# A change to a kernel

A Trainium2 kernel in Tile for eight cores. Each change is traced through the code before it is run; then its result is given, and at the end why.

## The inputs

From the reference program:

~~~python
D_MODEL = 2048
BATCH = 1
SEQ = 512
DEPTH = 1
CHUNK = 64
QBLOCK = 128
FOX_HEADS = 16
FOX_HEAD_DIM = 64
FOX_WIDTH = FOX_HEADS * FOX_HEAD_DIM
MLA_HEADS = 8
MLA_NOPE_DIM = 128
MLA_ROPE_DIM = 64
MLA_V_DIM = 128
MLA_Q_LORA = 512
MLA_KV_LORA = 256
MLA_QK_DIM = MLA_NOPE_DIM + MLA_ROPE_DIM
MLA_WIDTH = MLA_HEADS * MLA_V_DIM
ROPE_THETA = 10000.0
D_FF = 4 * D_MODEL
LN_EPS = 1e-5
RMS_EPS = 1e-6
N_ADA = 6
IN_SPLITS = (3 * FOX_WIDTH, FOX_HEADS, MLA_Q_LORA, MLA_KV_LORA, MLA_ROPE_DIM, D_MODEL, D_MODEL)
D_IN = sum(IN_SPLITS)
kernel_name = 'hybrid_fox_mla_sqrelu_block'
_drawn_inputs = setup_float32
def setup_float32(seed: int = 0) -> dict:
    key = jax.random.key(0)
    ks = jax.random.split(key, 24)
    beta = (8.0 * DEPTH) ** -0.25
    f32 = jnp.float32
    def nrm(k, shape, fan_in, mult=1.0):
        return jax.random.normal(k, shape, f32) * (fan_in ** -0.5) * mult
    def gain(k, shape):
        return 1.0 + 0.02 * jax.random.normal(k, shape, f32)
    def bias(k, shape):
        return 0.02 * jax.random.normal(k, shape, f32)
    return {
        'x': jax.random.normal(ks[0], (BATCH, SEQ, D_MODEL), f32),
        'c': jax.random.normal(ks[1], (BATCH, D_MODEL), f32),
        'w_ada': nrm(ks[2], (DEPTH, D_MODEL, N_ADA * D_MODEL), D_MODEL),
        'b_ada': bias(ks[3], (DEPTH, N_ADA * D_MODEL)),
        'w_in': nrm(ks[4], (DEPTH, D_MODEL, D_IN), D_MODEL),
        'b_forget': jax.random.uniform(ks[5], (DEPTH, FOX_HEADS), f32, minval=1.0, maxval=5.0),
        'g_q_norm': gain(ks[6], (DEPTH, MLA_Q_LORA)),
        'w_q_up': nrm(ks[7], (DEPTH, MLA_Q_LORA, MLA_HEADS * MLA_QK_DIM), MLA_Q_LORA),
        'g_kv_norm': gain(ks[8], (DEPTH, MLA_KV_LORA)),
        'w_kv_up': nrm(ks[9], (DEPTH, MLA_KV_LORA, MLA_HEADS * (MLA_NOPE_DIM + MLA_V_DIM)), MLA_KV_LORA),
        'w_branch_fox': nrm(ks[10], (DEPTH, FOX_WIDTH, D_MODEL), FOX_WIDTH),
        'w_branch_mla': nrm(ks[11], (DEPTH, MLA_WIDTH, D_MODEL), MLA_WIDTH),
        'w_out': nrm(ks[12], (DEPTH, D_MODEL, D_MODEL), D_MODEL, beta),
        'ln1_g': gain(ks[13], (DEPTH, D_MODEL)),
        'ln1_b': bias(ks[14], (DEPTH, D_MODEL)),
        'w_mlp_up': nrm(ks[15], (DEPTH, D_MODEL, D_FF), D_MODEL),
        'w_mlp_down': nrm(ks[16], (DEPTH, D_FF, D_MODEL), D_FF, beta),
        'ln2_g': gain(ks[17], (DEPTH, D_MODEL)),
        'ln2_b': bias(ks[18], (DEPTH, D_MODEL)),
    }
def setup_float32(seed=0):
    import zlib
    import numpy as np
    out = dict(_drawn_inputs(seed))
    spreads = {}
    factors = {'g_q_norm': 8.0,
     'w_q_up': 3.512,
     'g_kv_norm': 8.0,
     'ln1_g': 2.758,
     'ln1_b': 2.81,
     'ln2_g': 2.83,
     'ln2_b': 2.843}
    for name, (base, spread) in spreads.items():
        noise = np.random.default_rng([zlib.crc32(name.encode()), seed]).standard_normal(out[name].shape)
        drawn = base * np.exp(spread * noise) if base else spread * noise
        out[name] = __import__('jax').numpy.asarray(drawn.astype(out[name].dtype))
    for name, factor in factors.items():
        out[name] = (out[name] * factor).astype(out[name].dtype)
    return out
def setup_inputs():
    return {k: jnp.asarray(v).astype(jnp.bfloat16) for k, v in setup_float32(0).items()}
~~~

## The kernel

This version passes the check below.

~~~python
import math
import numpy as np
import ml_dtypes
from concourse import bass, mybir
F32 = mybir.dt.float32
BF = mybir.dt.bfloat16
ACT = mybir.ActivationFunctionType
ALU = mybir.AluOpType
AX = mybir.AxisListType
GROUPS = [list(range(8))]
ALL = ("core_a", "core_b", "hbm")
P = 128
D = 2048
S = 512
ALPHA = 2.0 ** 0.25
LN_EPS = 1e-5
RMS_EPS = 1e-6
CW = 106
MLA_SCALE = 192.0 ** -0.5
def input_shard_spec():
    return {
        "x": (None, None, ALL),
        "w_q_up": (None, None, ALL),
        "w_kv_up": (None, None, ALL),
        "w_branch_fox": (None, None, ALL),
        "w_branch_mla": (None, None, ALL),
        "w_out": (None, None, ALL),
        "w_mlp_up": (None, None, ALL),
        "w_mlp_down": (None, ALL, None),
        "ln1_g": (None, ALL),
        "ln1_b": (None, ALL),
        "ln2_g": (None, ALL),
        "ln2_b": (None, ALL),
    }
def _const_tables():
    bf = ml_dtypes.bfloat16
    ident = np.eye(P, dtype=np.float32)
    q = np.arange(P)[:, None]
    k = np.arange(P)[None, :]
    mask_f = np.where(k <= q, 0.0, -1e30)
    mask_m = np.where(k // 64 <= q // 64, 0.0, -1e30)
    g = CW * np.arange(8)[:, None] + np.arange(P)[None, :]
    valid = np.arange(P)[None, :] < CW
    isq = ((g >= 16) & (g < 528) & valid).astype(np.float32)
    iskv = ((g >= 528) & (g < 784) & valid).astype(np.float32)
    mats = [ident, mask_f, mask_m]
    selrot = np.zeros((P, P), np.float32)
    for i in range(64):
        p = 528 + 256 + i - 7 * CW
        selrot[p, i] = 1.0
        if i >= 32:
            selrot[p, 64 + i - 32] = -1.0
        else:
            selrot[p, 64 + i + 32] = 1.0
    fold = np.tile(np.eye(64, dtype=np.float32), (2, 2))
    mats += [selrot, fold]
    pos = np.arange(S, dtype=np.float32)
    inv = (10000.0 ** (-np.arange(0, 64, 2, dtype=np.float32) / 64)).astype(np.float32)
    ang = inv[:, None] * pos[None, :]
    cos = np.concatenate([np.cos(ang)] * 2, 0)
    sin = np.concatenate([np.sin(ang)] * 2, 0)
    return (
        np.ascontiguousarray(np.stack(mats, 1)).astype(bf),
        np.concatenate([cos, sin], 0).astype(bf),
        np.eye(16, dtype=np.float32),
        np.ascontiguousarray(np.stack([isq.T, iskv.T], 2)[:CW]).astype(bf),
        np.ones((8 * CW,), bf),
    )
def kernel(tc, ins, outs):
    nc = tc.nc
    mats_np, tabs_np, eye16_np, own_np, one_np = _const_tables()
    mats_d = nc.inline_tensor(mats_np, name="mats")
    tabs_d = nc.inline_tensor(tabs_np, name="tabs")
    eye_d = nc.inline_tensor(eye16_np, name="eye16")
    own_d = nc.inline_tensor(own_np, name="own")
    one_d = nc.inline_tensor(one_np, name="onevec")
    gcat = nc.dram_tensor("gcat", [8 * CW], BF)
    out = outs[0]
    with tc.sbuf_pool(name="main", bufs=1) as MP, tc.psum_pool(name="ps", bufs=1) as PS:
        def ring(shape, dtype, name):
            return MP.tile(shape, dtype, name=name, tag="w", bufs=20)
        def vring(shape, dtype, name):
            return MP.tile(shape, dtype, name=name, tag="v", bufs=7)
        def gbuf(name):
            return MP.tile([P, 8, 512], BF, name=name, tag="g8", bufs=4)
        def t(shape, dtype, name, bufs=1, tag=None):
            return MP.tile(shape, dtype, name=name, tag=tag or name, bufs=bufs)
        def f2(shape, dtype, name):
            return MP.tile(shape, dtype, name=name, tag="f2", bufs=8)
        def psA(shape, dtype=F32, name="psa"):
            return PS.tile(shape, dtype, name=name, tag="A", bufs=4)
        def psS(shape, dtype=F32, name="pss"):
            return PS.tile(shape, dtype, name=name, tag="S", bufs=2)
        def psT(shape, dtype=BF, name="pst"):
            return PS.tile(shape, dtype, name=name, tag="T", bufs=2)
        def exchange(dst, src, stream=None, **kw):
            with tc.collective(replica_groups=GROUPS, shared_outs=[dst], sems=1, stream=stream) as cc:
                (recv,) = cc.sems
                inc = cc.remote_dma_broadcast_einops(dst, src, remote_sem=recv, **kw)
                cc.wait_inc(recv, inc, acquire=[dst])
        mm = nc.tensor.matmul
        V = nc.vector
        A = nc.scalar
        GP = nc.gpsimd
        EN = mybir.EngineType
        A.preload_act_table_set("natural_log_exp_and_others")
        pid = nc.sync.partition_id()
        paced = []
        def wload(dst, src, eng=None):
            d = (eng or nc.sync).dma_start(out=dst, in_=src)
            depth = 4 if len(paced) < 5 else 3 if len(paced) < 12 else 2
            if len(paced) >= depth:
                tc.add_manual_dep(d.ins, paced[-depth].ins.name,
                                  mybir.DependencyInfo(mybir.DependencyClass.Sync, mybir.DependencyReason.DATA), reason="paced load")
            paced.append(d)
            return d
        def load_ada(v):
            tiles = []
            src = ins["w_ada"][0, :, bass.ds(pid * 256 + v * D, 256)].rearrange("(p k) c -> p k c", k=16)
            for h in range(2):
                a = ring([P, 8, 256], BF, f"ada{v}_{h}")
                wload(a[:], src[:, 8 * h:8 * h + 8, :])
                tiles.append(a)
            return tiles
        held = {}
        def hold(name, inst):
            tc.add_manual_dep(held[name].ins, inst.ins.name,
                              mybir.DependencyInfo(mybir.DependencyClass.Sync, mybir.DependencyReason.DATA), reason="exchanges first")
        def load_win(col, width, name):
            wt = ring([P, 16, width], BF, name)
            held[name] = wload(wt[:], ins["w_in"][0, :, bass.ds(col, width)].rearrange("(k p) c -> p k c", p=P))
            return wt
        ada = {}
        ms_region = tc.manual_schedule(engines={EN.SP, EN.PE, EN.DVE, EN.Activation})
        ms_region.__enter__()
        mats = t([P, 5, P], BF, "mats_sb")
        A.dma_start(out=mats[:, 0:1, :], in_=mats_d[:, 0:1, :])
        ident = mats[:, 0, :]
        xo = t([P, 4, 256], BF, "xo")
        A.dma_start(out=xo[:], in_=ins["x"][0].rearrange("(b p) d -> p b d", p=P))
        cT = t([P, 16], BF, "cT")
        A.dma_start(out=cT[:], in_=ins["c"][0, :].rearrange("(p k) -> p k", p=P))
        rows = t([8, 256], BF, "rows")
        GP.dma_start(out=gcat[0:16], in_=one_d[0:16])
        GP.dma_start(out=gcat[784:848], in_=one_d[784:848])
        GP.dma_start(out=gcat[16:528], in_=ins["g_q_norm"][0, :])
        GP.dma_start(out=gcat[528:784], in_=ins["g_kv_norm"][0, :])
        ada[1] = load_ada(1)
        nc.sync.dma_start(out=rows[0:6, :], in_=ins["b_ada"][0].rearrange("(v d) -> v d", v=6)[:, bass.ds(pid * 256, 256)])
        nc.sync.dma_start(out=rows[6:7, :], in_=ins["ln1_g"][:, :])
        nc.sync.dma_start(out=rows[7:8, :], in_=ins["ln1_b"][:, :])
        wc = load_win(pid * CW + 3072, CW, "wc")
        bfor = t([16, 1], BF, "bfor")
        nc.sync.dma_start(out=bfor[:], in_=ins["b_forget"][0, :].unsqueeze(1))
        own = t([CW, 1, 2], BF, "own")
        nc.sync.dma_start(out=own[:], in_=own_d[:, bass.ds(pid, 1), :])
        gown = t([CW, 1], BF, "gown")
        nc.sync.dma_start(out=gown[:], in_=gcat[bass.ds(pid * CW, CW)].unsqueeze(1))
        onehot = t([P, 2], F32, "onehot")
        nc.sync.dma_start(out=onehot[64:80, :], in_=eye_d[:, bass.ds(pid * 2, 2)])
        nc.sync.dma_start(out=onehot[96:112, :], in_=eye_d[:, bass.ds(pid * 2, 2)])
        whi = vring([P, 16, CW], BF, "whi")
        wlo = vring([P, 16, CW], BF, "wlo")
        wk = load_win(pid * P + 1024, P, "wk")
        ada[0] = load_ada(0)
        wq = load_win(pid * P, P, "wq")
        wv = load_win(pid * P + 2048, P, "wv")
        nc.sync.dma_start(out=mats[:, 1:5, :], in_=mats_d[:, 1:5, :])
        ones_bf = t([P, P], BF, "ones_bf")
        V.memset(ones_bf[:], 1.0)
        epsc = t([P, 4], F32, "epsc")
        V.memset(epsc[:, 0:2], 0.0)
        V.memset(epsc[:, 2:4], LN_EPS / ALPHA ** 2 * D / 8)
        ones_row = f2([P, S], F32, "ones_row")
        V.memset(ones_row[:], 1.0)
        qa = [t([112, S], BF, f"qa{h}") for h in range(2)]
        ka = [t([112, S], BF, f"ka{h}") for h in range(2)]
        for h in range(2):
            GP.memset(qa[h][64:96, :], 0.0)
            GP.memset(ka[h][64:96, :], 0.0)
        wqu = t([P, 5, 256], BF, "wqu")
        wkv = t([P, 4, 256], BF, "wkv")
        GP.memset(wqu[:, 0, :], 0.0)
        GP.memset(wkv[:, 0, :], 0.0)
        GP.memset(wkv[:, 3, :], 0.0)
        th = t([P, 16], F32, "th")
        A.activation(th[:], cT[:], ACT.Exp, scale=-1.0)
        sc = t([P, 16], F32, "sc")
        V.tensor_scalar(out=sc[:], in0=th[:], scalar1=1e30, scalar2=1.0, op0=ALU.min, op1=ALU.add)
        V.reciprocal(sc[:], sc[:])
        V.tensor_tensor(out=sc[:], in0=sc[:], in1=cT[:], op=ALU.mult)
        scb = t([P, 16, 2], BF, "scb")
        V.tensor_copy(scb[:, :, 0], sc[:])
        V.tensor_tensor(out=scb[:, :, 1], in0=sc[:], in1=scb[:, :, 0], op=ALU.subtract)
        xt = t([P, 2, S], BF, "xt")
        xps = []
        for j in range(2):
            xp = psT([P, S], BF, "xp")
            for b in range(4):
                nc.tensor.transpose(out=xp[:, b * P:(b + 1) * P], in_=xo[:, b, j * P:(j + 1) * P], identity=ident)
            xps.append(xp)
        def mod_mm(vs):
            ps = psS([P, len(vs), 2, 2], F32, "modp")
            for i, v in enumerate(vs):
                for j in range(2):
                    for k in range(16):
                        mm(ps[:, i, j, :], ada[v][k // 8][:, k % 8, j * P:(j + 1) * P], scb[:, k, :], start=k == 0, stop=k == 15)
            return ps
        def mod_sum(ps, vs, name):
            sums = t([P, len(vs), 2], F32, name)
            V.tensor_reduce(out=sums[:], in_=ps[:], axis=AX.X, op=ALU.add)
            return sums
        def mod_cols(vs, name):
            return mod_sum(mod_mm(vs), vs, name)
        warm = psA([P, S], name="warm")
        def keep_warm(n):
            for i in range(n):
                mm(warm[:], ident, xo[:, 0:2, :].rearrange("p b d -> p (b d)"), start=True, stop=True)
        keep_warm(4)
        def send_mod(v, name):
            mps = mod_cols((v,), f"mod{v}")
            ms = t([P, 2], F32, f"ms{v}")
            last = V.scalar_tensor_tensor(out=ms[:], in0=mps[:, 0, :], scalar=float(v), in1=vec[:, :, v], op0=ALU.add, op1=ALU.add)
            g = t([P, 8, 2], F32, f"mg{v}")
            exchange(g[:], ms[:], stream="st", repeat="R p f -> S p R f")
            return g, last
        vps = psS([P, 2, 8], BF, "vps")
        for j in range(2):
            nc.tensor.transpose(out=vps[:, j, :], in_=rows[:, j * P:(j + 1) * P], identity=mats[0:8, 0, 0:8])
        vec = t([P, 2, 8], F32, "vec")
        V.tensor_copy(vec[:], vps[:])
        mgs, last = send_mod(1, "scale")
        xT = [gbuf(f"xT{j}") for j in range(2)]
        for i, (j, ts) in enumerate([(0, slice(0, 256)), (0, slice(256, S)), (1, slice(0, S))]):
            last = V.tensor_copy(xt[:, j, ts], xps[j][:, ts])
            exchange(xT[j][:, :, ts], xt[:, j, ts], stream=("h0", "h1", "d0")[i], repeat="R p f -> S p R f")
        hold("wk", last)
        keep_warm(7)
        pcs = [psA([P, 256], name="pc") for _ in range(2)]
        DTS = [2 * r + j for j in range(2) for r in range(8)]
        def c_part(j, h):
            for q in range(2):
                for e, w in enumerate((whi, wlo)):
                    for r in range(4 * q, 4 * q + 4):
                        dt = 2 * r + j
                        mm(pcs[h][0:CW, :], w[:, dt, :], xT[j][:, r, 256 * h:256 * h + 256], start=e + dt == 0, stop=e == 1 and dt == 15)
        uT = [vring([P, 4, S], BF, f"uT{j}") for j in range(4)]
        def U(dt):
            return uT[2 * (dt % 2) + dt // 8][:, dt // 2 % 4, :]
        def make_u(j):
            for r in range(8):
                dt = 2 * r + j
                s1 = mgs[:, r, j:j + 1]
                s2 = mgh[:, r, j:j + 1]
                if r % 3 < 2 and r < 7:
                    V.tensor_scalar(out=U(dt), in0=xT[j][:, r, :], scalar1=s1, scalar2=s2, op0=ALU.mult, op1=ALU.add)
                else:
                    A.activation(U(dt), xT[j][:, r, :], ACT.Identity, bias=s2, scale=s1)
        wss = {}
        def scale_w(w, name, quads=((0, 0), (0, 1), (1, 0), (1, 1)), act=()):
            if name not in wss:
                wss[name] = ring([P, 16, P], BF, name)
            for j, q in quads:
                ds4 = slice(8 * q + j, 8 * q + 8, 2)
                if (j, q) in act:
                    for r in range(4 * q, 4 * q + 4):
                        A.activation(wss[name][:, 2 * r + j, :], w[:, 2 * r + j, :], ACT.Copy, scale=mgs[:, r, j:j + 1])
                else:
                    V.tensor_tensor(out=wss[name][:, ds4, :], in0=w[:, ds4, :],
                                    in1=mgs[:, 4 * q:4 * q + 4, j:j + 1].broadcast_to([P, 4, P]), op=ALU.mult)
        def kq_part(p, name, a=0, b=16):
            for i in range(a, b):
                dt = DTS[i]
                mm(p[:], wss[name][:, dt, :], xT[dt % 2][:, dt // 2, :], start=i == 0, stop=i == 15)
        def shift_bias(w, n, name):
            bp = psS([P, 2], F32, name + "p")
            for dt in range(16):
                mm(bp[0:n, :], w[:, dt, :], shl[:, dt // 2, dt % 2, :], start=dt == 0, stop=dt == 15)
            b = t([n, 1], F32, name)
            V.tensor_reduce(out=b[:], in_=bp[0:n, :], axis=AX.X, op=ALU.add)
            return b
        def w_hi(j, r):
            A.activation(whi[:, 2 * r + j, :], wc[:, 2 * r + j, :], ACT.Copy, scale=mgs[:, r, j:j + 1])
        def w_lo(j, r):
            dt = 2 * r + j
            V.scalar_tensor_tensor(out=wlo[:, dt, :], in0=wc[:, dt, :], scalar=mgs[:, r, j:j + 1], in1=whi[:, dt, :],
                                   op0=ALU.mult, op1=ALU.subtract)
        V.tensor_tensor(out=whi[:, 0:8:2, :], in0=wc[:, 0:8:2, :], in1=mgs[:, 0:4, 0:1].broadcast_to([P, 4, CW]), op=ALU.mult)
        for j in range(2):
            for r in range(8):
                if j or r > 3:
                    w_hi(j, r)
                w_lo(j, r)
        gof = t([CW, 1], F32, "gof")
        V.tensor_copy(gof[:], gown[:])
        for j in range(2):
            for h in range(2):
                c_part(j, h)
        scale_w(wk, "wks")
        pk = psA([P, S], name="pk")
        kq_part(pk, "wks", 0, 8)
        mgh, last = send_mod(0, "shift")
        kq_part(pk, "wks", 8, 16)
        shl = t([P, 8, 2, 2], BF, "shl")
        V.tensor_copy(shl[:, :, :, 0], mgh[:])
        V.tensor_tensor(out=shl[:, :, :, 1], in0=mgh[:], in1=shl[:, :, :, 0], op=ALU.subtract)
        scale_w(wq, "wqs", ((0, 0), (0, 1)), ((0, 1),))
        cb = shift_bias(wc, CW, "cb")
        cv = f2([CW, S], F32, "cv")
        chi = t([CW, S], BF, "cs")
        csq = f2([CW, S], BF, "csq")
        for h in range(2):
            hs = slice(256 * h, 256 * h + 256)
            V.tensor_scalar(out=cv[:, hs], in0=pcs[h][0:CW, :], scalar1=cb[:], scalar2=gof[:], op0=ALU.add, op1=ALU.mult)
            chi_op = A.copy(chi[:, hs], cv[:, hs])
        for h in range(2):
            hs = slice(256 * h, 256 * h + 256)
            A.activation(csq[:, hs], pcs[h][0:CW, :], ACT.Square, bias=cb[:])
        cgh = gbuf("cgh")
        cgl = gbuf("cgl")
        exchange(cgh[0:CW], chi[:], stream="h0", repeat="R p f -> S p R f")
        scale_w(wq, "wqs", ((1, 0), (1, 1)))
        kb = shift_bias(wk, P, "kb")
        pq = psA([P, S], name="pq")
        kq_part(pq, "wqs")
        rsp = psS([P, 4, 2], F32, "rsp")
        for b in range(4):
            mm(rsp[:, b, :], csq[:, b * P:(b + 1) * P], own[:, 0, :], start=True, stop=True)
        scale_w(wv, "wvs")
        rss = t([P, 8], F32, "rss")
        V.tensor_copy(rss[:], rsp[:].rearrange("p a b -> p (a b)"))
        rsg = t([P, 8, 8], F32, "rsg")
        exchange(rsg[:], rss[:], stream="st", repeat="R p f -> S p R f")
        qb = shift_bias(wq, P, "qb")
        V.tensor_scalar(out=qb[:], in0=qb[:], scalar1=0.125, scalar2=None, op0=ALU.mult)
        pv = psA([P, 4, P], name="pv")
        for b in range(4):
            for i, dt in enumerate(DTS):
                mm(pv[:, b, :], xT[dt % 2][:, dt // 2, b * P:(b + 1) * P], wss["wvs"][:, dt, :], start=i == 0, stop=i == 15)
        make_u(0)
        FG = slice(64, 80)
        nbf = t([16, 1], F32, "nbf")
        V.tensor_scalar(out=nbf[:], in0=bfor[:], scalar1=-1.0, scalar2=None, op0=ALU.mult)
        fy = f2([P, S], F32, "fy")
        V.tensor_scalar(out=fy[FG], in0=cgh[0:16, 0, :], scalar1=-1.0, scalar2=nbf[:], op0=ALU.mult, op1=ALU.add)
        fa = f2([P, S], F32, "fa")
        A.activation(fa[FG], fy[FG], ACT.Abs)
        A.activation(fa[FG], fa[FG], ACT.Exp, scale=-1.0)
        A.activation(fa[FG], fa[FG], ACT.Ln, bias=1.0)
        for h in range(2):
            V.tensor_scalar(out=ka[h][0:64, :], in0=pk[64 * h:64 * h + 64, :], scalar1=kb[64 * h:64 * h + 64, :], scalar2=None, op0=ALU.add)
        for h in range(2):
            A.activation(qa[h][0:64, :], pq[64 * h:64 * h + 64, :], ACT.Identity, bias=qb[64 * h:64 * h + 64, :], scale=0.125)
        make_u(1)
        V.scalar_tensor_tensor(out=fa[FG], in0=fy[FG], scalar=0.0, in1=fa[FG], op0=ALU.max, op1=ALU.add)
        fc = f2([P, S], F32, "fc")
        V.tensor_tensor_scan(out=fc[FG], data0=ones_row[FG], data1=fa[FG], initial=0.0, op0=ALU.mult, op1=ALU.add)
        V.tensor_copy(ka[0][FG, :], fc[FG])
        V.tensor_tensor(out=ka[0][96:112, :], in0=fc[FG], in1=ka[0][FG, :], op=ALU.subtract)
        V.tensor_copy(ka[1][FG, :], ka[0][FG, :])
        V.tensor_copy(ka[1][96:112, :], ka[0][96:112, :])
        clo = t([CW, S], BF, "rkv")
        V.tensor_tensor(out=clo[:], in0=cv[:], in1=chi[:], op=ALU.subtract)
        exchange(cgl[0:CW], clo[:], stream="h1", repeat="R p f -> S p R f")
        vb = shift_bias(wv, P, "vb")
        vf = t([P, 4, P], BF, "vf")
        V.tensor_copy(vf[:], pv[:])
        for h in range(2):
            for base in (64, 96):
                GP.tensor_copy(qa[h][base:base + 16, :], onehot[base:base + 16, h:h + 1].broadcast_to([16, S]))
        wg = []
        for s in range(2):
            src = ins["w_in"][0, :, bass.ds(pid * 256 + 3920 + s * D, 256)].rearrange("(k p) c -> p k c", p=P)
            for h in range(2):
                w = ring([P, 8, 256], BF, f"wg{s}_{h}")
                held[f"wg{s}_{h}"] = wload(w[:], src[:, 8 * h:8 * h + 8, :])
                wg.append(w)
            if s == 0:
                hold("wg0_0", chi_op)
                nc.sync.dma_start(out=wqu[16:CW, 0, 0:192], in_=ins["w_q_up"][0, 0:90, :])
                nc.sync.dma_start(out=wqu[0:CW, 1:4, 0:192], in_=ins["w_q_up"][0, 90:408, :].rearrange("(r p) c -> p r c", p=CW))
                nc.sync.dma_start(out=wqu[0:104, 4, 0:192], in_=ins["w_q_up"][0, 408:512, :])
                nc.sync.dma_start(out=wkv[104:CW, 0, :], in_=ins["w_kv_up"][0, 0:2, :])
                nc.sync.dma_start(out=wkv[0:CW, 1:3, :], in_=ins["w_kv_up"][0, 2:214, :].rearrange("(r p) c -> p r c", p=CW))
                nc.sync.dma_start(out=wkv[0:42, 3, :], in_=ins["w_kv_up"][0, 214:256, :])
                tabs = t([P, S], BF, "tabs_sb")
                nc.sync.dma_start(out=tabs[:], in_=tabs_d[:])
        bc4 = t([P, 4, 256], BF, "bc4")
        for i, nme in enumerate(("ln1_g", "ln1_b", "ln2_g", "ln2_b")):
            nc.sync.dma_start(out=bc4[:, i, :], in_=ins[nme][0, :].partition_broadcast(P))
        wbr = []
        for nme in ("w_branch_fox", "w_branch_mla"):
            w = ring([P, 8, 256], BF, nme)
            wload(w[:], ins[nme][0].rearrange("(k p) c -> p k c", p=P))
            wbr.append(w)
        wo = []
        for h in range(2):
            w = ring([P, 8, 256], BF, f"wo{h}")
            wload(w[:], ins["w_out"][0, h * 1024:(h + 1) * 1024, :].rearrange("(k p) c -> p k c", p=P))
            wo.append(w)
        for v in (2, 4, 3, 5):
            ada[v] = load_ada(v)
        w1 = []
        for h in range(8):
            w = ring([P, 2, 1024], BF, f"w1_{h}")
            held[f"w1_{h}"] = wload(w[:], ins["w_mlp_up"][0, h * 256:(h + 1) * 256, :].rearrange("(k p) c -> p k c", p=P))
            w1.append(w)
        w2 = []
        for h in range(8):
            w = ring([P, D], BF, f"w2_{h}")
            held[f"w2_{h}"] = wload(w[:], ins["w_mlp_down"][0, h * P:(h + 1) * P, :])
            w2.append(w)
        tg = [vring([P, 4, 256], F32, f"tg{h}") for h in range(2)]
        gps = {}
        def gates_mm(half, s, j, a=0, b=16):
            hs = slice(half * 256, half * 256 + 256)
            if j == 0 and a == 0:
                gps[half, s] = psA([P, 2, 256], name="gp")
            gp = gps[half, s]
            for dt in range(a, b):
                mm(gp[:, j, :], wg[2 * s + dt // 8][:, dt % 8, j * P:(j + 1) * P], U(dt)[:, hs],
                   start=dt == 0, stop=dt == 15)
        def gates_act(half, s):
            ge = f2([P, 2, 256], F32, "ge")
            A.activation(ge[:], gps[half, s][:], ACT.Exp, scale=-1.0)
            V.tensor_scalar(out=ge[:], in0=ge[:], scalar1=1e18, scalar2=None, op0=ALU.min)
            A.activation(ge[:], ge[:], ACT.Ln, bias=1.0)
            A.activation(tg[half][:, 2 * s:2 * s + 2, :], ge[:], ACT.Exp, scale=-1.0)
        def gates(half, s):
            gates_mm(half, s, 0)
            gates_mm(half, s, 1)
            gates_act(half, s)
        rtot = t([P, 4, 2], F32, "rtot")
        V.tensor_reduce(out=rtot[:].rearrange("p a b -> p (a b)"), in_=rsg[:].rearrange("p r f -> p f r"), axis=AX.X, op=ALU.add)
        V.tensor_scalar(out=rtot[:, :, 0], in0=rtot[:, :, 0], scalar1=1.0 / (512 * MLA_SCALE ** 2),
                        scalar2=RMS_EPS / MLA_SCALE ** 2, op0=ALU.mult, op1=ALU.add)
        V.tensor_scalar(out=rtot[:, :, 1], in0=rtot[:, :, 1], scalar1=1.0 / 256, scalar2=RMS_EPS, op0=ALU.mult, op1=ALU.add)
        rroot = t([P, 4, 2], F32, "rroot")
        A.activation(rroot[:], rtot[:], ACT.Ln)
        A.activation(rroot[:], rroot[:], ACT.Exp, scale=-0.5)
        rhl = [t([P, 4, 2], BF, f"rhl{e}") for e in range(2)]
        V.tensor_copy(rhl[0][:], rroot[:])
        V.tensor_tensor(out=rhl[1][:], in0=rroot[:], in1=rhl[0][:], op=ALU.subtract)
        for n, r0, r1 in ((CW, 0, 4), (104, 4, 5)):
            A.activation(wqu[0:n, r0:r1, 192:224], wqu[0:n, r0:r1, 160:192], ACT.Copy, scale=-1.0)
            A.copy(wqu[0:n, r0:r1, 224:256], wqu[0:n, r0:r1, 128:160])
        gates_mm(0, 0, 0)
        gates_mm(0, 0, 1)
        rbc = {}
        for i in (1, 0):
            rp = psA([P, S], name="rp")
            for b in range(4):
                for e in range(2):
                    mm(rp[:, b * P:(b + 1) * P], rhl[e][:, b, i:i + 1].broadcast_to([P, P]), ident, start=e == 0, stop=e == 1)
            rb = f2([P, S], F32, "rb")
            A.copy(rb[:], rp[:])
            rbc[i] = rb
        tabq = f2([P, S], F32, "tabq")
        def hilo(ps, scale_bc, name):
            full = f2([P, S], F32, name + "f")
            V.tensor_tensor(out=full[:], in0=ps[:], in1=scale_bc[:], op=ALU.mult)
            hi = t([P, S], BF, name)
            A.copy(hi[:], full[:])
            lo = t([P, S], BF, name + "l")
            V.tensor_tensor(out=lo[:], in0=full[:], in1=hi[:], op=ALU.subtract)
            return hi, lo
        mla = {}
        def fill_k():
            pkn = psA([P, S], name="pkn")
            for i, src in enumerate((cgh, cgl)):
                for r in range(4):
                    mm(pkn[:], wkv[0:CW, r, 0:P], src[0:CW, 4 + r, :], start=i + r == 0, stop=i * r == 3)
            V.tensor_tensor(out=tabq[:], in0=rbc[0][:], in1=tabs[:], op=ALU.mult)
            mla["k"] = hilo(pkn, rbc[1], "kn")
            gates_act(0, 0)
        def fill_q():
            pqn = psA([P, S], name="pqn")
            for i, src in enumerate((cgh, cgl)):
                for r in range(5):
                    n = 104 if r == 4 else CW
                    mm(pqn[:], wqu[0:n, r, 0:P], src[0:n, r, :], start=i + r == 0, stop=i * r == 4)
            mla["q"] = hilo(pqn, rbc[0], "qn")
        ybuf = [t([P, 2, 256], BF, f"y{h}") for h in range(2)]
        kr = t([P, S], BF, "kr")
        qr = t([P, S], BF, "qr")
        vm = t([P, 4, P], BF, "vm")
        def fill_kr():
            pra = psA([P, S], name="pra")
            mm(pra[:], mats[0:CW, 3, :], cgh[0:CW, 7, :], start=True, stop=True)
            krp = f2([P, S], BF, "krp")
            V.tensor_tensor(out=krp[:], in0=pra[:], in1=tabs[:], op=ALU.mult)
            return krp
        def fold_kr(krp):
            prb = psA([P, S], name="prb")
            mm(prb[:], mats[:, 4, :], krp[:], start=True, stop=True)
            A.copy(kr[:], prb[:])
        def fill_qr():
            pqr = psA([P, S], name="pqr")
            for r in range(5):
                n = 104 if r == 4 else CW
                mm(pqr[:], wqu[0:n, r, P:256], cgh[0:n, r, :], start=r == 0, stop=r == 4)
            V.tensor_tensor(out=qr[:], in0=pqr[:], in1=tabq[:], op=ALU.mult)
        def fill_vm():
            pvm = psA([P, 4, P], name="pvm")
            for b in range(4):
                for r in range(4):
                    mm(pvm[:, b, :], cgh[0:CW, 4 + r, b * P:(b + 1) * P], wkv[0:CW, r, P:256], start=r == 0, stop=r == 3)
            for b in range(4):
                A.activation(vm[:, b, :], pvm[:, b, :], ACT.Copy, scale=rroot[:, b, 1:2])
        g1h, s2p, gpr, bpr = [t([P, 2], F32, n) for n in ("g1h", "s2p", "gpr", "bpr")]
        def fill_gate1():
            mp2 = mod_cols((2,), "mod1")
            V.tensor_tensor(out=g1h[:], in0=mp2[:, 0, :], in1=vec[:, :, 2], op=ALU.add)
            V.tensor_scalar(out=g1h[:], in0=g1h[:], scalar1=1.0 / ALPHA, scalar2=None, op0=ALU.mult)
        mod2 = {}
        def mod2_mm(v):
            mod2[v] = mod_cols((v,), f"mod{v}")
        def mod2_g():
            V.scalar_tensor_tensor(out=s2p[:], in0=mod2[4][:, 0, :], scalar=1.0, in1=vec[:, :, 4], op0=ALU.add, op1=ALU.add)
            V.tensor_tensor(out=gpr[:], in0=vec[:, :, 6], in1=s2p[:], op=ALU.mult)
        def mod2_b():
            V.tensor_tensor(out=bpr[:], in0=mod2[3][:, 0, :], in1=vec[:, :, 3], op=ALU.add)
            V.tensor_tensor(out=s2p[:], in0=vec[:, :, 7], in1=s2p[:], op=ALU.mult)
            V.tensor_tensor(out=bpr[:], in0=bpr[:], in1=s2p[:], op=ALU.add)
        def att_s(kind, qi):
            w = (qi + 1) * P
            qs = slice(qi * P, qi * P + P)
            sp = psS([P, S], F32, "sp")
            if kind < 2:
                mm(sp[:, 0:w], qa[kind][:, qs], ka[kind][:, 0:w], start=True, stop=False)
                mm(sp[:, w - P:w], ident, mats[:, 1, :], start=False, stop=True)
            else:
                (kn, knl), (qn, qnl) = mla["k"], mla["q"]
                mm(sp[:, 0:w], qn[:, qs], kn[:, 0:w], start=True, stop=False)
                mm(sp[:, 0:w], qn[:, qs], knl[:, 0:w], start=False, stop=False)
                mm(sp[:, 0:w], qnl[:, qs], kn[:, 0:w], start=False, stop=False)
                mm(sp[:, 0:w], qr[:, qs], kr[:, 0:w], start=False, stop=False)
                mm(sp[:, w - P:w], ident, mats[:, 2, :], start=False, stop=True)
            nm = t([P, 1], F32, "nm", bufs=4)
            V.tensor_reduce(out=nm[:], in_=sp[:, 0:w], axis=AX.X, op=ALU.max, negate=True)
            pe = t([P, S], BF, "pe", bufs=4)
            sm = t([P, 1], F32, "sm", bufs=4)
            A.activation(pe[:, 0:w], sp[:, 0:w], ACT.Exp, bias=nm[:], accum_out=sm[:])
            return pe, sm
        def att_n(kind, qi, pe, sm):
            w = (qi + 1) * P
            rs = t([P, 1], F32, "rs", bufs=4)
            V.reciprocal(rs[:], sm[:])
            V.tensor_scalar(out=pe[:, 0:w], in0=pe[:, 0:w], scalar1=rs[:], scalar2=None, op0=ALU.mult)
        def att_t(kind, qi, pe, sm):
            pt = psT([P, 4, P], BF, "pt")
            for kb in range(qi + 1):
                nc.tensor.transpose(out=pt[:, kb, :], in_=pe[:, kb * P:(kb + 1) * P], identity=ident)
            pT = t([P, 4, P], BF, "pT", bufs=4)
            if kind == 2:
                A.copy(pT[:, 0:qi + 1, :], pt[:, 0:qi + 1, :])
            else:
                V.tensor_copy(pT[:, 0:qi + 1, :], pt[:, 0:qi + 1, :])
            return pT
        def att_v(kind, qi, half, pT):
            yp = psA([P, P], name="yp")
            vv = vf if kind < 2 else vm
            for kb in range(qi + 1):
                mm(yp[:], vv[:, kb, :], pT[:, kb, :], start=kb == 0, stop=kb == qi)
            o = slice((qi % 2) * P, (qi % 2) * P + P)
            if kind < 2:
                r = slice(64 * kind, 64 * kind + 64)
                V.tensor_scalar(out=ybuf[half][r, 0, o], in0=yp[r, :], scalar1=vb[r, :], scalar2=None, op0=ALU.add)
            else:
                A.copy(ybuf[half][:, 1, o], yp[:])
        mgb = []
        mts = {}
        bps = {}
        yg = []
        def branch_mm(half, s, j):
            if j == 0:
                bps[half, s] = psA([P, 2, 256], name="bp")
            for r in range(8):
                mm(bps[half, s][:, j, :], wbr[s][:, r, j * P:(j + 1) * P], yg[half][:, r, s * 256:s * 256 + 256], start=r == 0, stop=r == 7)
        def branch(half, s, done=False):
            if not done:
                branch_mm(half, s, 0)
                branch_mm(half, s, 1)
            bp = bps[half, s]
            mt = t([P, 2, 256], BF, f"mt{s}", tag="pT", bufs=4)
            V.tensor_tensor(out=mt[:], in0=bp[:], in1=tg[half][:, 2 * s:2 * s + 2, :], op=ALU.mult)
            mts[half, s] = mt
            if s == 1:
                ml = t([P, 2, 256], BF, "ml", tag=f"y{half}")
                last = V.tensor_tensor(out=ml[:], in0=mts[half, 0][:], in1=mt[:], op=ALU.add)
                hold(("w1_5", "w1_7")[half], last)
                g = gbuf(f"mgb{half}")
                mgb.append(g)
                exchange(g[:].rearrange("p r (t f) -> p r t f", t=2), ml[:], stream=f"h{half}", repeat="R p t f -> S p R t f")
        def send_y(half):
            g = gbuf(f"yg{half}")
            yg.append(g)
            exchange(g[:].rearrange("p r (t f) -> p r t f", t=2), ybuf[half][:], stream=f"h{half}",
                     repeat="R p t f -> S p R t f")
        units = [(k, 2 * h + q, h) for h in range(2) for ks in ((0, 1), (2,)) for q in range(2) for k in ks]
        fill = {1: [fill_k], 2: [fill_q, lambda: mla.update(kr=fill_kr())],
                3: [fill_qr, fill_vm, lambda: fold_kr(mla["kr"]), lambda: gates_mm(0, 1, 0)],
                4: [lambda: gates_mm(0, 1, 1, 0, 8)],
                5: [lambda: (gates_mm(0, 1, 1, 8, 16), gates_act(0, 1))],
                6: [lambda: gates_mm(1, 0, 0, 0, 8)], 7: [lambda: gates_mm(1, 0, 0, 8, 16)], 8: [fill_gate1],
                9: [lambda: gates_mm(1, 0, 1, 0, 8)], 10: [lambda: (gates_mm(1, 0, 1, 8, 16), gates_act(1, 0))],
                12: [lambda: branch_mm(0, 0, 0)], 13: [lambda: branch_mm(0, 0, 1)], 14: [lambda: gates_mm(1, 1, 0, 0, 8)]}
        stS, stT = {}, {}
        n = len(units)
        for i in range(n + 3):
            if i < n:
                stS[i] = att_s(*units[i][:2])
            if 1 <= i <= n:
                att_n(*units[i - 1][:2], *stS[i - 1])
            for f in fill.get(i, []):
                f()
            if 2 <= i <= n + 1:
                stT[i - 2] = att_t(*units[i - 2][:2], *stS[i - 2])
            if i >= 3:
                att_v(*units[i - 3], stT[i - 3])
                if i - 3 == n // 2 - 1:
                    send_y(0)
                if i - 3 == n - 1:
                    send_y(1)
        zz = []
        ug = []
        rstd1 = []
        zqs = []
        sg1 = []
        schls = []
        ops = {}
        def wout(half, j, a=0, b=16):
            if j == 0 and a == 0:
                zz.append(t([P, 2, 256], BF, f"z{half}", tag=f"ka{half}"))
                zqs.append(t([P, 2, 256], BF, "zq", tag=("knl", "qnl")[half]))
            if a == 0:
                ops[half, j] = psA([P, 256], name="op")
            op = ops[half, j]
            for k in range(a, b):
                mm(op[:], wo[k // 8][:, k % 8, j * P:(j + 1) * P], mgb[half][:, k // 2, (k % 2) * 256:(k % 2) * 256 + 256],
                   start=k == 0, stop=k == 15)
        def wout_out(half, j):
            z, zq, op = zz[half], zqs[half], ops[half, j]
            V.scalar_tensor_tensor(out=z[:, j, :], in0=op[:], scalar=g1h[:, j:j + 1], in1=xt[:, j, half * 256:half * 256 + 256],
                                   op0=ALU.mult, op1=ALU.add)
            V.tensor_tensor(out=zq[:, j, :], in0=z[:, j, :], in1=z[:, j, :], op=ALU.mult)
        def ln1_stats(half):
            z, zq = zz[half], zqs[half]
            sp = psS([P, 4], F32, "stp")
            for i, src in enumerate((z, zq)):
                for b in range(2):
                    for j in range(2):
                        mm(sp[:, 2 * i + b:2 * i + b + 1], src[:, j, b * P:(b + 1) * P], ones_bf[:, 0:1], start=j == 0, stop=j == 1)
            st = t([P, 4], F32, "st", bufs=2)
            V.tensor_tensor(out=st[:], in0=sp[:], in1=epsc[:], op=ALU.add)
            sg = t([P, 8, 4], F32, "sg", bufs=2)
            exchange(sg[:], st[:], stream="st", repeat="R p f -> S p R f")
            sg1.append(sg)
        def ln1_scale(half):
            sg = sg1[half]
            tot = t([P, 4], F32, "tot", bufs=2)
            V.tensor_reduce(out=tot[:], in_=sg[:].rearrange("p r f -> p f r"), axis=AX.X, op=ALU.add)
            m2 = t([P, 2], F32, "m2", bufs=2)
            V.tensor_tensor(out=m2[:], in0=tot[:, 0:2], in1=tot[:, 0:2], op=ALU.mult)
            V.scalar_tensor_tensor(out=m2[:], in0=m2[:], scalar=-1.0 / D, in1=tot[:, 2:4], op0=ALU.mult, op1=ALU.add)
            sc4 = t([P, 4], F32, f"sc4{half}")
            A.activation(m2[:], m2[:], ACT.Ln, scale=1.0 / D)
            A.activation(sc4[:, 0:2], m2[:], ACT.Exp, scale=-0.5)
            V.scalar_tensor_tensor(out=sc4[:, 2:4], in0=tot[:, 0:2], scalar=-1.0 / D, in1=sc4[:, 0:2], op0=ALU.mult, op1=ALU.mult)
            rstd1.append(sc4)
            dgs = [f2([P, 4, P], BF, "dg") for _ in range(2)]
            for i in range(2):
                A.activation(dgs[0][:, i, :], ident, ACT.Copy, scale=sc4[:, i:i + 1])
            shi = t([P, 4], BF, "shi", bufs=2)
            V.tensor_copy(shi[:], sc4[:])
            slo = t([P, 4], F32, f"slo{half}")
            V.tensor_tensor(out=slo[:], in0=sc4[:], in1=shi[:], op=ALU.subtract)
            for i in range(2, 4):
                V.tensor_scalar(out=dgs[0][:, i, :], in0=ident, scalar1=sc4[:, i:i + 1], scalar2=None, op0=ALU.mult)
            for i in range(4):
                if i < 3:
                    V.tensor_scalar(out=dgs[1][:, i, :], in0=ident, scalar1=slo[:, i:i + 1], scalar2=None, op0=ALU.mult)
                else:
                    A.activation(dgs[1][:, i, :], ident, ACT.Copy, scale=slo[:, i:i + 1])
            schls.append(dgs)
        zgs = {}
        def ln1_zg(half):
            zgs[half] = f2([P, 2, 256], F32, "zg")
            for j in range(2):
                V.tensor_scalar(out=zgs[half][:, j, :], in0=zz[half][:, j, :], scalar1=gpr[:, j:j + 1], scalar2=None, op0=ALU.mult)
        def ln1_bc(half):
            z, schl = zz[half], schls[half]
            bps2 = [psS([P, 2, P], F32, "bcp"), psA([P, 2, P], name="bcn")]
            for i, bp in enumerate(bps2):
                for e, dg in enumerate(schl):
                    mm(bp[:].rearrange("p a b -> p (a b)"), ones_bf[:], dg[:, 2 * i:2 * i + 2, :].rearrange("p a b -> p (a b)"),
                       start=e == 0, stop=e == 1)
            t1 = f2([P, 2, 256], F32, "t1")
            w1s = f2([P, 2, 256], F32, "w1s")
            rb, nb = [bp[:].rearrange("p a b -> p (a b)") for bp in bps2]
            u2 = t([P, 2, 256], BF, "u2", tag=f"qa{half}")
            g = gbuf(f"ug{half}")
            ug.append(g)
            for j in range(2):
                A.activation(w1s[:, j, :], nb, ACT.Identity, bias=bpr[:, j:j + 1], scale=gpr[:, j:j + 1])
                V.tensor_tensor(out=t1[:, j, :], in0=zgs[half][:, j, :], in1=rb, op=ALU.mult)
                last = V.tensor_tensor(out=u2[:, j, :], in0=t1[:, j, :], in1=w1s[:, j, :], op=ALU.add)
                exchange(g[:, :, j * 256:j * 256 + 256], u2[:, j, :], stream=f"{'hd'[j]}{half}", repeat="R p f -> S p R f")
            if half == 0:
                hold("w2_0", last)
        hT = [vring([P, 8, 256], BF, f"hT{h}") for h in range(2)]
        def up(half, hts):
            for pair in [hts[i:i + 2] for i in range(0, len(hts), 2)]:
                hps = [psA([P, 256], name="hp") for _ in pair]
                for j in range(2):
                    for hp, ht in zip(hps, pair):
                        for r in range(8):
                            k = 2 * r + j
                            mm(hp[:], w1[r][:, j, ht * P:(ht + 1) * P], ug[half][:, r, j * 256:j * 256 + 256], start=k == 0, stop=k == 15)
                for hp, ht in zip(hps, pair):
                    rl = t([P, 256], BF, "rl", bufs=3)
                    A.activation(rl[:], hp[:], ACT.Relu)
                    V.tensor_tensor(out=hT[half][:, ht, :], in0=rl[:], in1=rl[:], op=ALU.mult)
        g2 = t([P, 256], F32, "g2")
        gneg = t([P, 256], F32, "gneg")
        V.tensor_scalar(out=gneg[:], in0=bc4[:, 2, :], scalar1=-1.0 / D, scalar2=None, op0=ALU.mult)
        def gate2():
            gc = t([P, 2], F32, "gc")
            V.tensor_tensor(out=gc[:], in0=mod_cols((5,), "mod5")[:, 0, :], in1=vec[:, :, 5], op=ALU.add)
            gh = t([P, 2], BF, "gh")
            V.tensor_copy(gh[:], gc[:])
            gl = t([P, 2], F32, "gl")
            V.tensor_tensor(out=gl[:], in0=gc[:], in1=gh[:], op=ALU.subtract)
            dgs = []
            for src in (gc, gl):
                dg = f2([P, 2, P], BF, "g2d")
                for j in range(2):
                    A.activation(dg[:, j, :], ident, ACT.Copy, scale=src[:, j:j + 1])
                dgs.append(dg)
            return dgs
        def gate2_bc(dgs):
            g2p = psS([P, 256], F32, "g2p")
            for e, dg in enumerate(dgs):
                mm(g2p[:], ones_bf[:], dg[:].rearrange("p a b -> p (a b)"), start=e == 0, stop=e == 1)
            A.copy(g2[:], g2p[:])
        x1 = []
        def residual(half):
            for b in (2 * half, 2 * half + 1):
                x = t([P, 256], F32, "x1", tag="pe", bufs=4)
                zt = psT([P, 2, P], BF, "zt")
                for j in range(2):
                    nc.tensor.transpose(out=zt[:, j, :], in_=zz[half][:, j, (b % 2) * P:(b % 2) * P + P], identity=ident)
                s4 = rstd1[half]
                V.tensor_scalar(out=x[:], in0=zt[:].rearrange("p a b -> p (a b)"), scalar1=s4[:, b % 2:b % 2 + 1],
                                scalar2=s4[:, 2 + b % 2:3 + b % 2], op0=ALU.mult, op1=ALU.add)
                V.scalar_tensor_tensor(out=x[:], in0=x[:], scalar=ALPHA, in1=bc4[:, 0, :], op0=ALU.mult, op1=ALU.mult)
                V.scalar_tensor_tensor(out=x[:], in0=bc4[:, 1, :], scalar=ALPHA, in1=x[:], op0=ALU.mult, op1=ALU.add)
                x1.append(x)
        parts, rvs, rr, sts, sgs, outs_d, sqs, obs, rss2, rgs = {}, {}, {}, {}, {}, {}, {}, {}, {}, {}
        WHOLE = [(0, 256, 2)]
        SPLIT = [(0, 192, 2), (192, 64, 8)]
        def down_mm(b, pieces, i, ch):
            c0, w, per = pieces[i]
            half = b // 2
            ts = slice((b % 2) * P, (b % 2) * P + P)
            key = (b, i)
            if ch == 0:
                parts[key] = (vring if w >= 192 else f2)([P, 8, w], BF, f"part{b}_{i}")
            last = ch == 8 // per - 1
            dst = parts[key][:, per * ch:per * ch + per, :]
            n = per // 2 if last else per
            for h in range(per // n):
                dp = psA([P, n, w], name="dp")
                for ht in range(8):
                    r0 = per * ch + n * h
                    rhs = w2[ht][:].rearrange("p (r c) -> p r c", r=8)[:, r0:r0 + n, c0:c0 + w]
                    mm(dp[:], hT[half][:, ht, ts], rhs, start=ht == 0, stop=ht == 7)
                if i == 1 and h == 1:
                    V.tensor_copy(dst[:, n:per], dp[:])
                else:
                    A.copy(dst[:, n * h:n * h + n], dp[:])
            if last:
                rvs[key] = (ring if w >= 192 else f2)([P, 8, w], BF, f"rv{b}_{i}")
                exchange(rvs[key][:], parts[key][:], stream=f"d{(b + i) % 2}", rearrange="R p S f -> S p R f")
        def ln2_sum(b, pieces, i):
            c0, w, _ = pieces[i]
            cs = slice(c0, c0 + w)
            np_ = len(pieces)
            if i == 0:
                sts[b] = t([P, 2, np_ + 1], F32, f"st2_{np_}", bufs=2 if np_ == 1 else 1)
                V.memset(sts[b][:, 0, np_:], 0.0)
                V.memset(sts[b][:, 1, np_:], LN_EPS * D ** 2 / 8)
                rr[b] = t([P, 256], F32, "r", tag=("cs", "rkv")[b % 2])
            rv, st, r = rvs[b, i], sts[b], rr[b]
            if b == 3:
                ap = psS([P, w], F32, "ap")
                for k in range(8):
                    mm(ap[:], ident, rv[:, k, :], start=k == 0, stop=k == 7)
            else:
                for h in (4, 2):
                    V.tensor_tensor(out=rv[:, 0:h, :], in0=rv[:, 0:h, :], in1=rv[:, h:2 * h, :], op=ALU.add)
                ap = t([P, w], F32, "ap", tag="pT", bufs=4)
                V.tensor_tensor(out=ap[:], in0=rv[:, 0, :], in1=rv[:, 1, :], op=ALU.add)
            a3 = t([P, 256], F32, "a3", tag=("vf", "vm")[b % 2])
            V.tensor_tensor(out=a3[:, cs], in0=ap[:], in1=g2[:, cs], op=ALU.mult)
            V.scalar_tensor_tensor(out=r[:, cs], in0=a3[:, cs], scalar=1.0, in1=x1[b][:, cs], op0=ALU.mult, op1=ALU.add,
                                   accum_out=st[:, 0, i:i + 1])
        def ln2_sq(b, pieces, i):
            c0, w, _ = pieces[i]
            cs = slice(c0, c0 + w)
            r, st = rr[b], sts[b]
            rq2 = t([P, 256], F32, "rq2", tag="pT", bufs=4)
            sqs[b] = A.activation(rq2[:, cs], r[:, cs], ACT.Square, scale=D ** 0.5, accum_out=st[:, 1, i:i + 1])
        def ln2_send(b, pieces):
            n = len(pieces) + 1
            sg = t([P, 8, 2, n], F32, f"sg2_{n}")
            exchange(sg[:], sts[b][:], stream="st" if b < 3 else "sl", repeat="R p f i -> S p R f i")
            sgs[b] = sg
            rg = f2([P, 256], F32, "rg")
            V.tensor_tensor(out=rg[:], in0=rr[b][:], in1=bc4[:, 2, :], op=ALU.mult)
            rgs[b] = rg
        def ln2_out(b):
            sg = sgs[b]
            tot = t([P, 2], F32, "tot2", bufs=2)
            V.tensor_reduce(out=tot[:], in_=sg[:].rearrange("p r f i -> p f r i"), axis=AX.XY, op=ALU.add)
            m2 = t([P, 1], F32, "m22", bufs=2)
            V.scalar_tensor_tensor(out=m2[:], in0=tot[:, 0:1], scalar=tot[:, 0:1], in1=tot[:, 1:2], op0=ALU.mult, op1=ALU.subtract)
            V.scalar_tensor_tensor(out=rgs[b][:], in0=gneg[:], scalar=tot[:, 0:1], in1=rgs[b][:], op0=ALU.mult, op1=ALU.add)
            rs = t([P, 1], F32, "rs2", bufs=2)
            A.activation(m2[:], m2[:], ACT.Ln, scale=-1.0 / D ** 2)
            A.activation(rs[:], m2[:], ACT.Exp, scale=-0.5)
            rss2[b] = rs
        def ln2_last(b):
            ob = t([P, 256], BF, "ob", bufs=2)
            V.scalar_tensor_tensor(out=ob[:], in0=rgs[b][:], scalar=rss2[b][:], in1=bc4[:, 3, :], op0=ALU.mult, op1=ALU.add)
            obs[b] = ob
        def ln2_gather(b):
            ob = obs[b]
            og = ring([P, 8, 256], BF, f"og{b}")
            for i, tk in enumerate([slice(0, P)] if b < 3 else [slice(0, 64), slice(64, P)]):
                exchange(og[tk], ob[tk], stream=f"h{b % 2}" if b < 3 else f"o{i}", repeat="R p f -> S p R f")
                outs_d[b] = nc.sync.dma_start(out=out[0, b * P + tk.start:b * P + tk.stop, :], in_=og[tk].rearrange("p r f -> p (r f)"))
        branch(0, 0, True)
        branch(0, 1)
        gates_mm(1, 1, 0, 8, 16)
        gates_mm(1, 1, 1)
        gates_act(1, 1)
        branch(1, 0)
        branch(1, 1)
        wout(0, 0)
        wout_out(0, 0)
        wout(0, 1)
        wout_out(0, 1)
        mod2_mm(4)
        ln1_stats(0)
        mod2_g()
        ln1_zg(0)
        ln1_scale(0)
        wout(1, 0)
        mod2_mm(3)
        mod2_b()
        ln1_bc(0)
        wout(1, 1)
        wout_out(1, 0)
        wout_out(1, 1)
        g2d = gate2()
        up(0, (0, 1))
        ln1_stats(1)
        gate2_bc(g2d)
        ln1_zg(1)
        ln1_scale(1)
        up(0, (2, 3))
        up(0, (4,))
        ln1_bc(1)
        up(0, (5,))
        up(0, (6, 7))
        residual(0)
        up(1, (0, 1, 2, 3))
        residual(1)
        up(1, (4, 5, 6, 7))
        for b in range(4):
            order = [(WHOLE, 0, ch) for ch in range(4)] if b < 3 else [(SPLIT, 0, ch) for ch in range(4)] + [(SPLIT, 1, 0)]
            for n, (pieces, i, ch) in enumerate(order):
                if b and n == len(order) - 1:
                    ln2_out(b - 1)
                    ln2_last(b - 1)
                    ln2_gather(b - 1)
                down_mm(b, pieces, i, ch)
                if b and n == 0:
                    ln2_sum(b - 1, WHOLE, 0)
                if b and n == len(order) - 3:
                    ln2_sq(b - 1, WHOLE, 0)
                    ln2_send(b - 1, WHOLE)
        for i in range(2):
            ln2_sum(3, SPLIT, i)
            ln2_sq(3, SPLIT, i)
        ln2_send(3, SPLIT)
        ln2_out(3)
        ln2_last(3)
        ln2_gather(3)
        tc.add_manual_dep(outs_d[2].ins, sqs[3].ins.name,
                          mybir.DependencyInfo(mybir.DependencyClass.Sync, mybir.DependencyReason.DATA), reason="moments first")
        ms_region.__exit__(None, None, None)
~~~

## The check

Each version is built for the chip and then run in the instruction-level simulator with its race detector on. The run must end, and the outputs must be finite and agree with the reference within bounds. A version can fail by a data race, a semaphore race, a deadlock, NaN or inf, wrong values, a read of memory that it has not written, or a refusal by the build. The simulator fills memory that was never written with NaN and refuses most reads of bytes that still belong to an earlier tile. Tile gives a tile its slot at its first write; tiles of one tag take their slots in the order in which the code first writes them, while other ready work may be reordered; a deadlock over slots is found when the kernel is built.

## Change 1, to the kernel above

~~~diff
--- before.py
+++ after.py
@@ -161,6 +161,7 @@
         nc.sync.dma_start(out=onehot[96:112, :], in_=eye_d[:, bass.ds(pid * 2, 2)])
         whi = vring([P, 16, CW], BF, "whi")
         wlo = vring([P, 16, CW], BF, "wlo")
+        wss = {n: t([P, 16, P], BF, n, tag="ws", bufs=3) for n in ("wks", "wqs", "wvs")}
         wk = load_win(pid * P + 1024, P, "wk")
         ada[0] = load_ada(0)
         wq = load_win(pid * P, P, "wq")
@@ -256,10 +257,7 @@
                     V.tensor_scalar(out=U(dt), in0=xT[j][:, r, :], scalar1=s1, scalar2=s2, op0=ALU.mult, op1=ALU.add)
                 else:
                     A.activation(U(dt), xT[j][:, r, :], ACT.Identity, bias=s2, scale=s1)
-        wss = {}
         def scale_w(w, name, quads=((0, 0), (0, 1), (1, 0), (1, 1)), act=()):
-            if name not in wss:
-                wss[name] = ring([P, 16, P], BF, name)
             for j, q in quads:
                 ds4 = slice(8 * q + j, 8 * q + 8, 2)
                 if (j, q) in act:
@@ -300,6 +298,7 @@
         pk = psA([P, S], name="pk")
         kq_part(pk, "wks", 0, 8)
         mgh, last = send_mod(0, "shift")
+        hold("wv", last)
         kq_part(pk, "wks", 8, 16)
         shl = t([P, 8, 2, 2], BF, "shl")
         V.tensor_copy(shl[:, :, :, 0], mgh[:])
~~~

### Trace

1. The hunks, in order.
   - Before `wk`, a dict `wss` of three `[P, 16, P]` BF tiles goes into `MP` under a new tag `ws`, bufs=3.
   - In `scale_w`, the lazy `ring(...)` allocation on tag `w` goes, and so does the later empty `wss = {}`.
   - After `send_mod(0, "shift")`, `hold("wv", last)` makes the `wv` load on SP wait for a DVE instruction.

2. Names. `scale_w` and `kq_part` read `wss["wks"]`, `wss["wqs"]` and `wss["wvs"]`, and all three keys exist. Each tile gets its quads (0,0), (0,1), (1,0), (1,1), with `ds4` covering 0,2,4,6, then 8..14, then the odd indices. So all 16 blocks are written before `kq_part` or the `pv` loop finishes reading. Three tiles share three slots, so no `ws` slot is reused.

3. Ring `w`. First writes were `ada1` ×2, `wc`, `wk`, `ada0` ×2, `wq`, `wv` (8), with the scaled weights interleaved later. Now `wg` ×4 gives 12, `wbr` 14, `wo` 16 and `ada[2]`, `ada[4]` 20. The 21st, `ada3_0`, reuses an early slot whose readers (`mod_mm((1,))`, `shift_bias(wc...)`) come long before the late loads. Fewer entrants ease this ring.

4. Does the hold make a cycle? SP is in the manual schedule, so `wv` holds back `mats[:, 1:5, :]` and every later SP load. `last` is the `ms0` `scalar_tensor_tensor`. It needs `ada[0]`, `scb`, `vec` and earlier DVE work reading `wc`, `wk`, `gown` and `mgs`. All SP loads among these precede `wv`. PE before it runs `c_part` and `kq_part(pk, "wks", 0, 8)`, needing none of `wv`, masks or `wg`.

5. Would the `scale` exchange sit behind `wv` on SP? The unchanged `hold(("w1_5", "w1_7")[half], last)` holds a load written before `send_y`, on a result that needs `yg`. Exchanges queued on SP in code order would close that cycle already, so they do not wait there. The `ident` reads cannot be tied to `mats[:, 1:5, :]` either: `hold("wk", last)` already puts that load behind copies fed by `ident` transposes. Pacing makes `wv` (index 7) wait on index 4, `ada0_0`, which is earlier. No cycle follows.

6. Space. A `ws` tile is 16·128·2 = 4096 B per partition, so the tag adds 12288 B, while `ring` stays at `bufs=20`. Is there room? The large tags, in bytes:
   - `w` 20·4096 = 81920; `v` 7·4096 = 28672; `g8` 4·8192 = 32768; `f2` 8·2048 = 16384. Together 159744.

7. The named tiles, in bytes:
   - `mats` 1280, `xo` 2048, `rows` 512, `ones_bf` 256: 4096.
   - `qa`, `ka` 4096; `wqu` 2560; `wkv` 2048; `xt` 2048: running 14848.
   - `cs`, `rkv` 2048; `vf`, `vm` 2048; `kn`, `knl`, `qn`, `qnl` 4096: running 23040.
   - `bc4` 2048; `tabs` 1024; `y0`, `y1` 2048; `kr`, `qr` 2048: running 30208.
   - `pe` 4096; `pT` 4096; `rl` 1536; `g2`, `gneg` 2048; `ob` 1024: running 43008.
   
   Without the many small statistics tiles the old kernel needs 159744 + 43008 = 202752 B. Tiles on fewer partitions reserve the same bytes.

8. The Trainium skill's SBUF page gives 224 KiB active per partition, less 16 KiB of DMA-descriptor scratch, about 208 KiB usable: 212992 B. The old sum leaves 10240 B before small tiles, consistent with a kernel that builds. The new sum is 202752 + 12288 = 215040 B, already 2048 B over. The small tiles (`rsg` 256, `sg` 2·128, `nm`, `sm`, `rs`, `sg2_2`, `sg2_3`, `mg0`, `mg1`, `vec` and dozens of padded columns) only add to that, probably several KiB.

9. Could slots overlap in time and hide this? One pool `main` holds every tag for the whole kernel, and a tag reserves bufs times its largest tile, so `ws` keeps its 12 KiB after `wvs` is dead. Nothing in the diff shrinks `w` to pay for it.

10. Weighing. Ordering, names and the new hold close. The space total exceeds the usable partition on every schedule and is met at allocation, before any run. The remaining doubt is whether the allocator's limit is exactly 208 KiB. The forecast is a refusal by the build for lack of SBUF.

Verdict before the run: the build refuses it (chance of passing: 14 in 100).

### Result

The version was refused by the build.

~~~text
ValueError: Not enough space for pool "main" with 213.25 kb per partition, max_allocated=0 in MemoryType.SB. There was 207.8740234375 kb per partition left
Pool allocated at kernel.py:90
~~~

## Trying a fix

Step 8 found it: pool "main" needs 213.25 kb against 207.8740234375 kb left, and the added `ws` tag holds 12 kb of that. At least 5.376 kb must go. The scaled weights left `ring`, so two of its 4 kb slots can pay.

~~~diff
--- before.py
+++ after.py
@@ -79,5 +79,5 @@
     with tc.sbuf_pool(name="main", bufs=1) as MP, tc.psum_pool(name="ps", bufs=1) as PS:
         def ring(shape, dtype, name):
-            return MP.tile(shape, dtype, name=name, tag="w", bufs=20)
+            return MP.tile(shape, dtype, name=name, tag="w", bufs=18)
         def vring(shape, dtype, name):
             return MP.tile(shape, dtype, name=name, tag="v", bufs=7)
~~~

Eighteen `w` slots bring the pool to 205.25 kb, 2.62 kb under the limit, with all three `ws` slots kept. The risk is a slot deadlock. Counted in order, `ada4_0` follows `ada1_0`, and the later loads follow earlier tiles of the ring. Each earlier tile's last reader needs neither the load that takes its slot nor any load queued behind that one. `w1` and `w2` together take 16 slots. The hold on `wv` also closes, so passing is likely. Chance of passing: 84 in 100.

The patched version passed the check.

The run confirms that the pool fits and that the new hold on `wv` and the 18-slot ring close without a deadlock or race in the simulator; the patched version was not run on a chip. The patch cures the fault and keeps the `ws` tag and the hold whole. It gives up two `w` slots, and with them some room for loads ahead of their use. No other place needs mending.

## Why change 1 failed

The deciding rule is that a pool reserves, for each tag, `bufs` times its largest tile, whether or not the slots are live together. It comes from the pool's own allocation scheme, and the totals of the build bear it out.

Before the change the scaled weights drew on the shared slots of tag `w`, so three more names there cost no space. In a tag of their own they are charged in full.

On a chip. The build refuses this version, so no program exists and nothing reaches a chip.

The trace in hindsight. The forecast was right, by the right cause, and steps 6 to 9 decided it. The listed tiles of step 7 sum as stated. The old pool was 201.25 KiB, or 206080 B, so the unlisted small tiles take 3328 B, which fits the guess of several KiB in step 8. The result settles the doubt left in step 10: the limit is slightly under 208 KiB. The refused build did not test the hold of steps 4 and 5; the patched version keeps that line and runs to the end, as they concluded. Step 5 argued partly from the unchanged kernel passing.

To carry over. When tiles move from a shared ring to a tag of their own, add the new tag's `bufs` times its largest tile to the pool's total, take off any slots given up in the old ring, and compare the sum with the space that is left.
